# A change to a kernel

A Trainium2 kernel in Tile. Each change is traced through the code before it is run; then its result is given, and at the end why.

## The inputs

From the reference program:

~~~python
D_MODEL = 1024
BATCH = 1
SEQ = 2048
DEPTH = 2
N_MIXERS = 2
RMS_EPS = 1e-6
LN_EPS = 1e-5
CHUNK = 128
A_WIDTH = 2 * D_MODEL
A_GROUPS = 8
A_GROUP_DIM = A_WIDTH // A_GROUPS
B_WIDTH = 3 * D_MODEL // 2
B_HEADS = 12
B_HEAD_DIM = B_WIDTH // B_HEADS
CONV_WIDTH = 4
RG_C = 8.0
N_A_LAYERS = (DEPTH + 1) // 2
N_B_LAYERS = DEPTH // 2
kernel_name = "hybrid_sgu_rglru_trunk"
_drawn_inputs = setup_inputs
def setup_inputs(seed: int = 0) -> dict:
    key = jax.random.key(seed)
    ks = jax.random.split(key, 20)
    f32 = jnp.float32
    x = jax.random.normal(ks[0], (BATCH, SEQ, D_MODEL), f32)
    norm_w = 1.0 + 0.05 * jax.random.normal(ks[1], (DEPTH, D_MODEL), f32)
    a_w_in = jax.random.normal(ks[2], (N_A_LAYERS, D_MODEL, 3 * A_WIDTH), f32) * D_MODEL ** -0.5
    a_ln_w = 1.0 + 0.05 * jax.random.normal(ks[3], (N_A_LAYERS, A_WIDTH), f32)
    a_ln_b = 0.02 * jax.random.normal(ks[4], (N_A_LAYERS, A_WIDTH), f32)
    a_w_s = jax.random.normal(ks[5], (N_A_LAYERS, A_GROUPS, CHUNK, CHUNK), f32) * CHUNK ** -0.5
    a_b_s = 1.0 + 0.05 * jax.random.normal(ks[6], (N_A_LAYERS, A_GROUPS, CHUNK), f32)
    a_w_out = jax.random.normal(ks[7], (N_A_LAYERS, A_WIDTH, D_MODEL), f32) * A_WIDTH ** -0.5
    b_w_in = jax.random.normal(ks[8], (N_B_LAYERS, D_MODEL, 2 * B_WIDTH), f32) * D_MODEL ** -0.5
    b_conv_w = jax.random.normal(ks[9], (N_B_LAYERS, CONV_WIDTH, B_WIDTH), f32) * CONV_WIDTH ** -0.5
    b_conv_b = 0.02 * jax.random.normal(ks[10], (N_B_LAYERS, B_WIDTH), f32)
    b_gate_a_w = jax.random.normal(ks[11], (N_B_LAYERS, B_HEADS, B_HEAD_DIM, B_HEAD_DIM), f32) * B_HEAD_DIM ** -0.5
    b_gate_a_b = 0.02 * jax.random.normal(ks[12], (N_B_LAYERS, B_WIDTH), f32)
    b_gate_x_w = jax.random.normal(ks[13], (N_B_LAYERS, B_HEADS, B_HEAD_DIM, B_HEAD_DIM), f32) * B_HEAD_DIM ** -0.5
    b_gate_x_b = 0.02 * jax.random.normal(ks[14], (N_B_LAYERS, B_WIDTH), f32)
    a_c = jax.random.uniform(ks[15], (N_B_LAYERS, B_WIDTH), f32, minval=0.9, maxval=0.999)
    a0 = a_c ** (1.0 / RG_C)
    b_lambda = jnp.log(a0) - jnp.log1p(-a0)
    b_w_out = jax.random.normal(ks[16], (N_B_LAYERS, B_WIDTH, D_MODEL), f32) * B_WIDTH ** -0.5
    norm_f_w = 1.0 + 0.05 * jax.random.normal(ks[17], (D_MODEL,), f32)
    return {
        "x": x, "norm_w": norm_w,
        "a_w_in": a_w_in, "a_ln_w": a_ln_w, "a_ln_b": a_ln_b,
        "a_w_s": a_w_s, "a_b_s": a_b_s, "a_w_out": a_w_out,
        "b_w_in": b_w_in, "b_conv_w": b_conv_w, "b_conv_b": b_conv_b,
        "b_gate_a_w": b_gate_a_w, "b_gate_a_b": b_gate_a_b,
        "b_gate_x_w": b_gate_x_w, "b_gate_x_b": b_gate_x_b,
        "b_lambda": b_lambda, "b_w_out": b_w_out,
        "norm_f_w": norm_f_w,
    }
def setup_inputs(seed=0):
    import zlib
    import numpy as np
    out = dict(_drawn_inputs(seed))
    spreads = {}
    factors = {'a_ln_w': 4.599,
     'a_ln_b': 22.41,
     'a_b_s': 2.999,
     'b_gate_a_b': 55.233,
     'b_gate_x_b': 27.137}
    for name, (base, spread) in spreads.items():
        noise = np.random.default_rng([zlib.crc32(name.encode()), seed]).standard_normal(out[name].shape)
        drawn = base * np.exp(spread * noise) if base else spread * noise
        out[name] = __import__('jax').numpy.asarray(drawn.astype(out[name].dtype))
    for name, factor in factors.items():
        out[name] = (out[name] * factor).astype(out[name].dtype)
    return out
~~~

## The kernel

This version passes the check below. Parts that the changes do not touch are left out, as marked.

~~~python
from contextlib import ExitStack
import numpy as np
import concourse.bass as bass
import concourse.tile as tile
from concourse import mybir
from concourse._compat import with_exitstack
F32 = mybir.dt.float32
F32R = mybir.dt.float32r
AF = mybir.ActivationFunctionType
ALU = mybir.AluOpType
P = 128
D = 1024
S = 2048
AW = 2048
BW = 1536
NH = 12
T = 512
TB = 2 * T
NB = S // TB
RMS_EPS = 1e-6
LN_EPS = 1e-5
C_NA, C_NB, C_NF = 0, 8, 16
C_LNW, C_LNB = 24, 40
C_CW, C_CB = 56, 104
C_GA, C_GX, C_LAM = 116, 128, 140
# ... lines 26 to 37 stand in the diff
    wops = ctx.enter_context(tc.tile_pool(name="wops", bufs=8))
    raws = ctx.enter_context(tc.tile_pool(name="raws", bufs=4))
    smp = ctx.enter_context(tc.tile_pool(name="smp", bufs=2))
    work = ctx.enter_context(tc.tile_pool(name="work", bufs=12))
    pjp = ctx.enter_context(tc.tile_pool(name="pjp", bufs=3, space=bass.MemoryType.PSUM))
    pbp = ctx.enter_context(tc.tile_pool(name="pbp", bufs=2, space=bass.MemoryType.PSUM))
    def pj(name):
        return pjp.tile([P, 2, T], F32, tag="pj", name=name)
    def pb(name):
        return pbp.tile([P, T], F32, tag="pb", name=name)
    def wk(name):
        return work.tile([P, 1032], F32, tag="wk", name=name)[:, :TB].rearrange(
            "p (a t) -> p a t", a=2
        )
    def sm(name, tag="sm"):
        return smp.tile([P, T], F32, tag=tag, name=name)
    def split(dst, src):
        nc.scalar.copy(dst[:, 0], src)
        nc.vector.tensor_tensor(dst[:, 1], src, dst[:, 0].bitcast(F32), ALU.subtract)
    saved = {}
    made = []
    def wop(name):
        return wops.tile([P, 2, T], F32R, tag="wop", name=name)
    def prep_v(i, c):
        st = {}
        def load(k):
            def f():
                st[k] = raws.tile([P, 2, T], F32, tag="raw", name=f"rv{i}_{c}_{k}")
                nc.sync.dma_start(
                    st[k], WV[c * 8 + 2 * k : c * 8 + 2 * k + 2].rearrange("k p t -> p k t")
                )
            return f
        def make(kt):
            def f():
                t = wop(f"wv{i}_{c}_{kt}")
                split(t, st[kt // 2][:, kt % 2, :])
                return t
            return f
        return [((i, "v", c, kt), make(kt), load(kt // 2) if kt % 2 == 0 else None)
                for kt in range(8)]
# ... lines 78 to 84 stand in the diff
                nc.sync.dma_start(st[h], WI[m, h])
        def make(p):
            def f():
                lf, rt = st[0], st[1]
                if p == 1:
# ... lines 90 to 109 stand in the diff
                    saved[m, p] = tc.dram_tile([P, 2, T], F32, name=f"keep{m}_{p}")
                    nc.sync.dma_start(saved[m, p], t.bitcast(F32))
# ... lines 112 to 125 stand in the diff
            st[0] = raws.tile([P, 2, T], F32, tag="raw", name=f"rg{i}_{b}")
            nc.sync.dma_start(st[0][:, 0], WG[b])
        def make():
            t = wop(f"wg{i}_{b}")
            split(t, st[0][:, 0])
            return t
        return [((i, "g", b), make, load)]
    def woven(items, more={}):
        out, prev = [], None
        for k, it in enumerate([*items, None]):
            o = {key[2]: (key, f, load) for key, f, load in it} if it else {}
            for p in (1, -4, 5, -3, 6, 2, 7):
                if p > 0 and it:
                    out.append(o[p])
                if p < 0 and prev:
                    out.append(prev[-p])
                out += more.get((k, p), [])
            prev = o
# ... lines 144 to 150 stand in the diff
        for c in range(4):
            units = prep_v(i, c)
            if i == 0 and c > 0:
                more = ahead.pop(0) + ahead.pop(0)
                for kt in range(8):
                    stream.append(units[kt])
                    stream += more[2 * kt : 2 * kt + 2]
            else:
# ... lines 159 to 179 stand in the diff
    at = {}
    for k, (key, _, _) in enumerate(stream):
        if key is not None:
            at[key] = len(at)
    loads, makes = [0, 0], [0, 0]
    def advance(c, n, f):
        while c[0] < len(stream) and c[1] <= n:
            key, make, load = stream[c[0]]
            f(key, make, load)
            c[0] += 1
            c[1] += key is not None
    def take(key):
        def load(key, make, load):
            if load is not None:
                load()
        def make(key, make, load):
            t = make()
            if key is not None:
                ready[key] = t
        advance(loads, at[key] + FAR, load)
        advance(makes, at[key] + LOOK, make)
        return ready.pop(key)
    def mm3(out, sh, sl, mh, ml, first, last):
        for n, (s, m) in enumerate(((sh, mh), (sh, ml), (sl, mh))):
            nc.tensor.matmul(
                out, lhsT=s, rhs=m, start=first and n == 0, stop=last and n == 2,
                skip_group_check=True,
            )
    pp = const.tile([P, N_PAR], F32, name="pp")
    nc.sync.dma_start(pp, par)
    def col(c):
        return pp[:, c : c + 1]
    ones = const.tile([P, P], F32, name="ones")
    eps = const.tile([P, 2], F32, name="eps")
    halo = const.tile([P, NH, 3], F32, name="halo")
    state = const.tile([P, NH], F32, name="state")
    c8 = const.tile([P, NH], F32, name="c8")
    c8n = const.tile([P, NH], F32, name="c8n")
    nc.gpsimd.memset(ones, 1.0)
    warm = pb("warm")
    for _ in range(10):
# ... lines 221 to 224 left out
    nc.gpsimd.memset(state, 0.0)
    sgu = {}
    def setup_sgu():
        wc = wk("wcT0")
        wcv = wc.rearrange("p a t -> p (a t)").rearrange("p (g t) -> p g t", t=P)
        nc.sync.dma_start(wcv, wsT)
# ... lines 231 to 234 left out
        bsb = wk("bsb")
        nc.sync.dma_start(bsb.rearrange("p a t -> p (a t)"), bs.broadcast_to([P, 1024]))
        bsv = bsb.rearrange("p a (g t) -> p (a g) t", t=P)
        rs = pj("rs")
        for h in range(2):
            nc.tensor.matmul(
                rs[:, h, :], lhsT=ones, rhs=wcv[:, 4 * h : 4 * h + 4, :], start=True, stop=True
            )
        rsv = rs.rearrange("p a (g t) -> p (a g) t", t=P)
        b2 = [wk(f"bias2_{h}") for h in range(2)]
        for j in range(16):
            nc.vector.scalar_tensor_tensor(
                b2[j // 8].rearrange("p a (g t) -> p (a g) t", t=P)[:, j % 8, :],
                rsv[:, j // 2, :], col(C_LNB + j), bsv[:, j // 2, :], ALU.mult, ALU.add,
            )
        sgu[0] = (wc, *b2)
        sgu["d"] = [tc.dram_tile([P, 2, T], F32, name=f"sgud{k}") for k in range(3)]
        for d, t in zip(sgu["d"], sgu[0]):
            nc.sync.dma_start(d, t)
    def load_sgu(i):
        ts = [wk(f"sgu{i}_{k}") for k in range(3)]
        for d, t in zip(sgu["d"], ts):
            nc.sync.dma_start(t, d)
        sgu[i] = tuple(ts)
    def setup_lru():
        lam = pp[:, C_LAM : C_LAM + NH]
# ... lines 261 to 263 left out
        nc.scalar.activation(e, e, AF.Exp, scale=-1.0)
# ... lines 265 to 278 left out
        nc.scalar.activation(m, x, AF.Identity, bias=eps[:, e : e + 1], scale=scale)
# ... lines 280 to 284 left out
    class Norm:
        def __init__(self, name):
            self.name, self.acc, self.n = name, None, 0
        def add(self, t, eng=nc.vector):
            for kk in range(2):
                if self.acc is None:
                    self.acc = sm(f"sa_{self.name}", "acc")
                    nc.scalar.activation(self.acc, t[:, kk, :], AF.Square)
                else:
                    q = sm(f"sq_{self.name}_{self.n}")
                    nc.scalar.activation(q, t[:, kk, :], AF.Square)
                    eng.tensor_tensor(self.acc, self.acc, q, ALU.add)
                self.n += 1
        def finish(self, r):
            st = pb(f"st_{self.name}")
            nc.tensor.matmul(st, lhsT=ones, rhs=self.acc, start=True, stop=True)
            rsqrt(r, st, sm(f"nm_{self.name}"), self.acc, 1.0 / D, 0)
# ... lines 302 to 305 left out
    QUADS = [(a, th, g) for g in range(2) for th in range(2) for a in range(2)]
# ... lines 307 to 314 left out
    def top(name):
        return tops.tile([P, 2, 2, T], F32R, tag="top", name=name)
    def top_of(name, src):
        t = top(name)
        split(t, src)
        return t
    class Sums:
        def __init__(self, name, q, have=None):
            self.name, self.q, self.o = name, q, dict(have or {})
        def make(self, *ps):
# ... lines 325 to 340 left out
    class Pair:
        def __init__(self, i, m, tp, outs, c21, finish):
            self.i, self.m, self.tp, self.outs = i, m, tp, outs
            self.c21, self.finish = c21, finish
            self.id = f"{i}_{m}"
        def mm(self, p, out, first):
            w = take((self.i, self.m, p))
            for n in range(4):
                ws = slice(n * P, (n + 1) * P)
                t = self.tp[n // 2][p]
                mm3(
                    out, w[:, 0, ws], w[:, 1, ws], t[:, 0, n % 2, :], t[:, 1, n % 2, :],
                    first and n == 0, n == 3,
                )
# ... lines 355 to 379 left out
    def run_pairs(pairs, hooks):
# ... lines 381 to 398 left out
    def out_round(i, m0, tp, x, after=None, orders=(MADE, MADE)):
        for g in range(2):
            acc = {}
            def mm(p, out, first):
                w = take((i, m0 + g, p))
                for n in range(2):
                    for kk in range(2):
                        ws = slice((2 * n + kk) * P, (2 * n + kk + 1) * P)
                        mm3(
                            out[:, n], w[:, 0, ws], w[:, 1, ws], tp[p][:, 0, kk, :],
                            tp[p][:, 1, kk, :], first and kk == 0, kk == 1,
                        )
# ... lines 411 to 421 left out
    def load_y(i, name, yd):
        q = []
        for a in range(2):
            t = tops.tile([P, 2, 2, T], F32, tag="top", name=f"{name}_{a}")
            nc.sync.dma_start(t, yd[a].rearrange("h p k t -> p h k t"))
            q.append(t)
        return Sums(name, {(a, th): q[a][:, th] for a in range(2) for th in range(2)}).make(*USED)
    def y_tile(name):
        return tc.dram_tile([2, 2, P, 2, T], F32, name=name)
    def spill_y(yd, j, a, t):
        nc.sync.dma_start(yd[a].rearrange("h p k t -> p h k t")[:, :, j % 2, :], t)
    def a_values(i, bt, step):
        vd = [tc.dram_tile([8, P, T], F32, name=f"vd{i}_{c}") for c in range(4)]
        stats = const.tile([P, 8, 4, 6], F32, tag="bn", name=f"bn{i}")
        def mm(c, kt, w, tt, out):
            n, a = kt // 2, kt % 2
            b = bt[a, tt // 4][n // 2]
            ts = slice((tt % 4) * P, (tt % 4 + 1) * P)
            mm3(
                out, b[:, 0, n % 2, ts], b[:, 1, n % 2, ts], w[:, 0], w[:, 1], kt == 0, kt == 7
            )
# ... lines 443 to 453 left out
        for th in range(2):
# ... lines 455 to 461 left out
        for c in range(1, 4):
            acc = [pj(f"pv{i}_{c}_{k}") for k in range(3)]
            last = [pb(f"pv{i}_{c}_{k}") for k in range(3, 5)]
            for kt in range(8):
                wt = take((i, "v", c, kt))
                for tt in range(8):
                    out = acc[tt // 2][:, tt % 2] if tt < 6 else last[tt - 6]
                    mm(c, kt, wt, tt, out)
# ... lines 470 to 472 left out
            evict(c, 6, last)
# ... lines 474 to 476 left out
        rs = const.tile([P, 3, 8], F32, tag="rstd", name=f"rstd{i}")
        rsqrt(rs[:, 0], mv[:, :, 1], rs[:, 1], rs[:, 2], 1.0, 1)
        return vd, mv, rs[:, 0]
    def a_gates(i, tp, values):
        vd, mv, rstd = values
        wc, *b2 = sgu[i]
        wcv = wc.rearrange("p a t -> p (a t)").rearrange("p (g t) -> p g t", t=P)
        yd = [y_tile(f"ya{i}_{r}") for r in range(4)]
        u, v, s = {}, {}, {}
        def load_v(j):
            v[j] = []
            for th in range(2):
                t = wk(f"vl{i}_{j}_{th}")
# ... lines 490 to 494 left out
                for n in range(4):
                    tt = 4 * th + n
                    nc.vector.tensor_scalar(
                        tv[:, n], tv[:, n], mv[:, tt, 0:1], rstd[:, tt : tt + 1],
                        ALU.subtract, ALU.mult,
                    )
                v[j].append(tv)
        def spatial(j, cc):
            t = wk(f"sp{i}_{j}_{cc}")
            bias = b2[j // 4].rearrange("p a (g t) -> p (a g) t", t=P)
            k = (2 * j + cc) % 8
            for th in range(2):
                pS = pb(f"ps{i}_{j}_{cc}{th}")
# ... lines 508 to 512 left out
                nc.vector.scalar_tensor_tensor(
                    t[:, th].rearrange("p (n t) -> p n t", t=P),
                    pS.rearrange("p (n t) -> p n t", t=P), col(C_LNW + 2 * j + cc),
                    bias[:, k : k + 1, :].broadcast_to([P, 4, P]), ALU.mult, ALU.add,
                )
            nc.vector.tensor_tensor(u[j][cc], u[j][cc], t, ALU.mult)
        def outs(name):
            return lambda: (wk(f"{name}a"), wk(f"{name}b"))
        def act(f):
            return lambda dst, src: nc.scalar.activation(dst, src, f)
        def end_u(j):
            def f(oa, ob):
                nc.scalar.activation(oa, oa, AF.Gelu_apprx_tanh)
                nc.scalar.activation(ob[:, 1], ob[:, 1], AF.Gelu_apprx_tanh)
                u[j] = (oa, ob)
            return f
        def end_g(j):
            def f(oa, ob):
                nc.scalar.activation(ob[:, 1], ob[:, 1], AF.Silu)
                nc.scalar.activation(oa, oa, AF.Silu)
                for cc, t in ((1, ob), (0, oa)):
                    nc.vector.tensor_tensor(u[j][cc], u[j][cc], t, ALU.mult)
                    spill_y(yd[j // 2], j, cc, u[j][cc])
            return f
        pairs, hooks = [], {}
        load_v(0)
        for j in range(8):
            pairs.append(Pair(
                i, I_UG + 2 * j, tp, outs(f"u{i}_{j}"), act(AF.Gelu_apprx_tanh), end_u(j)
            ))
            pairs.append(Pair(
                i, I_UG + 2 * j + 1, tp, outs(f"g{i}_{j}"), act(AF.Silu), end_g(j)
            ))
            k = 2 * j + 1
            hooks[k, 4] = [lambda j=j: spatial(j, 0)]
            hooks[k, 6] = [lambda j=j: spatial(j, 1)]
            if j < 7:
                hooks[k, 6].append(lambda j=j: load_v(j + 1))
# ... lines 551 to 564 stand in the diff
            for k in range(3):
                nc.vector.scalar_tensor_tensor(
                    xf, xb[:, k : k + TB], col(C_CW + 4 * n + k), xf, ALU.mult, ALU.add
                )
            self.ch = work.tile([P, 2, T], F32R, tag="wk", name=f"xch{self.id}")
# ... lines 570 to 670 stand in the diff
                t = x[a, th, g]
                for kk in range(2):
                    c = C_NF + 4 * g + 2 * kk + a
                    nc.vector.scalar_tensor_tensor(
                        t[:, kk], t[:, kk], col(c), rb, ALU.mult, ALU.mult
                    )
                nc.sync.dma_start(ov[g, a][:, :, span(i, th)], t)
    class Half:
        def __init__(self, i, th):
            self.i, self.th, self.x = i, th, {}
        def load(self, in_tops=False):
            i, th = self.i, self.th
            if not in_tops:
                self.x = load_x(i, th, "xa")
                return
            for g in range(2):
                t = tops.tile([P, 2, 2, T], F32, tag="top", name=f"xt{i}_{g}")
                for a in range(2):
                    nc.sync.dma_start(t[:, a], xv[g, a][:, :, span(i, th)])
                    self.x[a, th, g] = t[:, a]
        def norm(self, eng=nc.vector):
            i, th = self.i, self.th
            nm = Norm(f"a{i}_{th}")
            for g in range(2):
                for a in range(2):
                    nm.add(self.x[a, th, g], eng)
            self.r = sm(f"ra{i}_{th}", "rb")
            nm.finish(self.r)
        def scale(self):
            for g in range(2):
                for a in range(2):
                    t = self.x[a, self.th, g]
                    for kk in range(2):
                        c = C_NA + 4 * g + 2 * kk + a
                        nc.vector.scalar_tensor_tensor(
                            t[:, kk], t[:, kk], col(c), self.r, ALU.mult, ALU.mult
                        )
        def split(self, bt):
            for g in range(2):
                for a in range(2):
                    bt.setdefault((a, self.th), []).append(
                        top_of(f"b{self.i}_{a}{self.th}{g}", self.x[a, self.th, g])
                    )
    first = Half(0, 0)
    first.load()
    first.norm()
    first.scale()
    bt = {}
    first.split(bt)
    second = Half(0, 1)
    pending = []
    for i in range(NB):
        tpa = {}
        def step(c, kt):
            if c > 0:
                return
            if kt == 0:
                if i == 0:
                    second.load(True)
                    second.norm()
                    second.scale()
                second.split(bt)
            if kt in (1, 3) and pending:
                pending.pop(0)()
            if kt in (8, 12):
                g = (kt - 8) // 4
                have = {1: bt[0, 0][g], 2: bt[1, 0][g], 3: bt[1, 1][g]}
                hx = first.x | second.x
                q = {(a, th): hx[a, th, g] for a in range(2) for th in range(2)}
                tpa[g] = Sums(f"ha{i}_{g}", q, have)
                tpa[g].make(*((5, 6, 7, 4) if g == 0 else (5,)))
            if kt == 14:
                if i == 0:
                    setup_sgu()
                    setup_lru()
                else:
                    load_sgu(i)
        values = a_values(i, bt, step)
        tpa[1].make(6, 7, 4)
        yd = a_gates(i, [tpa[0].o, tpa[1].o], values)
        x = {}
        tp = load_y(i, f"ya{i}_0", yd[0])
        for th in range(2):
# ... lines 754 to 814 stand in the diff
                r = sm(f"rf{i}_{th}", "rb")
# ... lines 816 to 849 stand in the diff
    def outs(w):
        r = w.shape[0] // 512
        v = w.reshape(r, 2, 2, P, 2, 2, 2, P)
# ... lines 853 to 865 stand in the diff
    import concourse.bacc as bacc
    from concourse.bass_utils import run_bass_kernel_spmd
    def cols(a):
        return np.asarray(a).reshape(-1, P).T
    conv = np.asarray(b_conv_w)[0].reshape(4, NH, P).transpose(2, 1, 0).reshape(P, 4 * NH)
    par = np.concatenate(
        [
            cols(norm_w[0]), cols(norm_w[1]), cols(norm_f_w), cols(a_ln_w[0]), cols(a_ln_b[0]),
            conv, cols(b_conv_b[0]), cols(b_gate_a_b[0]), cols(b_gate_x_b[0]), cols(b_lambda[0]),
# ... lines 875 to 887 stand in the diff
        "in_bs": np.asarray(a_b_s)[0].reshape(1, 1024),
    }
    arrays = {k: np.ascontiguousarray(a) for k, a in arrays.items()}
    nc = bacc.Bacc("TRN2", target_bir_lowering=False, num_devices=1, dynamic_dma_scratch_size=1024)
    args = [
        nc.dram_tensor(k, a.shape, mybir.dt.from_np(a.dtype), kind="ExternalInput").ap()
        for k, a in arrays.items()
    ]
    args.append(nc.dram_tensor("outT", (D, S), F32, kind="ExternalOutput").ap())
    with tile.TileContext(nc) as tc:
        trunk(tc, *args)
    r = run_bass_kernel_spmd(nc, [arrays], core_ids=[0])
    return np.ascontiguousarray(r.results[0]["outT"].T)[None]
~~~

## The check

Each version is built for the chip and then run in the instruction-level simulator with its race detector on. The run must end, and the outputs must be finite and agree with the reference within bounds. A version can fail by a data race, a semaphore race, a deadlock, NaN or inf, wrong values, a read of memory that it has not written, or a refusal by the build. The simulator fills memory that was never written with NaN and refuses most reads of bytes that still belong to an earlier tile. Tile gives a tile its slot at its first write; tiles of one tag take their slots in the order in which the code first writes them, while other ready work may be reordered; a deadlock over slots is found when the kernel is built.

## Change 1, to the kernel above

~~~diff
--- before.py
+++ after.py
@@ -26,12 +26,11 @@
 N_PAR = 152
 MADE = (1, 5, 6, 2, 7, 3, 4)
 USED = (1, 5, 6, 2, 7, 4, 3)
-I_UG, I_AO, I_BI, I_BO = 0, 16, 24, 36
-N_ITEMS = 42
-EARLY = range(I_BI, I_BI + 4)
-ENDS = (1, 6, 2, 7, 4, 5, 3)
+I_UG, I_AO = 0, 16
+N_ITEMS = 24
+AG = ((0, 0), (1, 0), (0, 1), (1, 1))
 @with_exitstack
-def trunk(ctx: ExitStack, tc: tile.TileContext, xT, WI, WV, WG, par, wsT, bs, outT):
+def trunk(ctx: ExitStack, tc: tile.TileContext, xT, WI, WV, WB, WO, WG, par, wsT, bs, outT):
     nc = tc.nc
     const = ctx.enter_context(tc.tile_pool(name="const", bufs=1))
     tops = ctx.enter_context(tc.tile_pool(name="tops", bufs=14))
@@ -78,7 +77,6 @@
     def prep_item(i, m, keep=False, use=True):
         st = {}
         tag = f"{i}_{m}" if use else f"c{m}"
-        eng = nc.vector if use else nc.gpsimd
         def load():
             for h in range(2):
                 st[h] = raws.tile([P, 2, T], F32, tag="raw", name=f"raw{tag}_{h}")
@@ -90,20 +88,20 @@
                     src = lf[:, 0]
                 elif p == 5:
                     src = st["s"] = sm(f"s{tag}")
-                    eng.tensor_tensor(src, rt[:, 0], rt[:, 1], ALU.add)
+                    nc.vector.tensor_tensor(src, rt[:, 0], rt[:, 1], ALU.add)
                 elif p == 6:
                     src = st["s"]
-                    eng.tensor_tensor(src, src, lf[:, 0], ALU.subtract)
+                    nc.vector.tensor_tensor(src, src, lf[:, 0], ALU.subtract)
                 elif p == 2:
                     src = lf[:, 1]
                 elif p == 7:
                     src = rt[:, 0]
-                    eng.tensor_tensor(src, lf[:, 0], src, ALU.subtract)
+                    nc.vector.tensor_tensor(src, lf[:, 0], src, ALU.subtract)
                 elif p == 4:
                     src = rt[:, 1]
                 else:
                     src = lf[:, 1]
-                    eng.tensor_tensor(src, src, st["s"], ALU.subtract)
+                    nc.vector.tensor_tensor(src, src, st["s"], ALU.subtract)
                 t = wop(f"w{tag}_{p}")
                 split(t, src)
                 if keep:
@@ -112,14 +110,26 @@
                 return t
             return f
         return [((i, m, p), make(p), load if p == 1 else None) for p in MADE]
-    def load_item(i, m, order=MADE):
+    def load_item(i, m):
         def make(p):
             def f():
                 t = wop(f"w{i}_{m}_{p}")
                 nc.sync.dma_start(t.bitcast(F32), saved[m, p])
                 return t
             return f
-        return [((i, m, p), make(p), None) for p in order]
+        return [((i, m, p), make(p), None) for p in MADE]
+    def prep_two(keys, name, src):
+        st = {}
+        def load():
+            st[0] = raws.tile([P, 2, T], F32, tag="raw", name=f"r{name}")
+            nc.sync.dma_start(st[0], src)
+        def make(k):
+            def f():
+                t = wop(f"w{name}_{k}")
+                split(t, st[0][:, k])
+                return t
+            return f
+        return [(key, make(k), load if k == 0 else None) for k, key in enumerate(keys)]
     def prep_g(i, b):
         st = {}
         def load():
@@ -144,7 +154,7 @@
         return out
     ahead = [
         [(None, f, load) for _, f, load in prep_item(0, m, keep=True, use=False)]
-        for m in [*range(I_AO, I_BI), *range(I_BO, N_ITEMS), *EARLY]
+        for m in range(I_AO, N_ITEMS)
     ]
     stream = []
     for i in range(NB):
@@ -159,21 +169,33 @@
                 stream += units
         more = {}
         if i == 0:
-            for k in (0, 2, 4, 5, 6, 7, 8, 9, 10, 12, 13, 14):
+            for k in (0, 4):
                 n = ahead.pop(0)
                 more |= {(k, 6): n[:3], (k, 2): n[3:6], (k, 7): n[6:]}
         stream += woven([prep_item(i, m) for m in range(I_UG, I_AO)], more)
-        for m in range(I_AO, I_BI):
+        for m in range(I_AO, N_ITEMS):
             stream += load_item(i, m)
-        stream += woven(
-            [
-                prep_item(i, m, keep=True) if i == 0 and m not in EARLY else load_item(i, m)
-                for m in range(I_BI, I_BO)
-            ],
-            {(2 * b + 1, 2): prep_g(i, b) for b in range(6)},
-        )
-        for m in range(I_BO, N_ITEMS):
-            stream += load_item(i, m, ENDS if (i, m) == (NB - 1, N_ITEMS - 1) else MADE)
+        for n in range(NH):
+            tile_x, tile_g = (
+                prep_two([(i, "b", n, z, u) for u in range(2)], f"b{i}_{n}{z}", WB[n, z])
+                for z in range(2)
+            )
+            if n == 0:
+                stream += [tile_x[0], tile_g[0], tile_x[1], tile_g[1]]
+                continue
+            stream += tile_x
+            if n % 2 == 1:
+                stream += prep_g(i, n // 2)
+            stream += tile_g
+        for a, g in AG:
+            for r in range(2):
+                stream += prep_two(
+                    [(i, "o", r, a, g, kk) for kk in range(2)], f"o{i}_{r}{a}{g}", WO[r, g, a]
+                )
+        for a, g in AG:
+            stream += prep_two(
+                [(i, "o", 2, a, g, kk) for kk in range(2)], f"o{i}_2{a}{g}", WO[2, g, a]
+            )
     assert not ahead
     LOOK, FAR = 4, 8
     ready = {}
@@ -551,14 +573,21 @@
         run_pairs(pairs, hooks)
         return yd
     class Head:
-        def __init__(self, i, n):
+        def __init__(self, i, n, gw, yd):
             self.i, self.n, self.id = i, n, f"{i}_{n}"
-        def conv(self, xb):
+            self.gw, self.yd = gw, yd
+        def flat(self, t):
+            return t.rearrange("p a t -> p (a t)")
+        def conv(self, px, rb):
             n = self.n
+            xb = work.tile([P, 1032], F32, tag="wk", name=f"xb{self.id}")
+            nc.vector.tensor_tensor(
+                xb[:, 3 : 3 + TB].rearrange("p (a t) -> p a t", a=2), px, rb, ALU.mult
+            )
             nc.gpsimd.tensor_copy(xb[:, 0:3], halo[:, n, :])
             nc.gpsimd.tensor_copy(halo[:, n, :], xb[:, TB : TB + 3])
             xc = self.xc = wk(f"xc{self.id}")
-            xf = xc.rearrange("p a t -> p (a t)")
+            xf = self.flat(xc)
             nc.scalar.activation(
                 xf, xb[:, 3 : 3 + TB], AF.Identity, bias=col(C_CB + n), scale=col(C_CW + 4 * n + 3)
             )
@@ -570,101 +599,119 @@
             self.cl = work.tile([P, 2, T], F32R, tag="wk", name=f"xcl{self.id}")
             nc.scalar.copy(self.ch, xc)
             nc.vector.tensor_tensor(self.cl, xc, self.ch.bitcast(F32), ALU.subtract)
-        def gates(self, th, w):
+        def silu(self, pg, rb):
+            self.sg = wk(f"sg{self.id}")
+            nc.vector.tensor_tensor(self.sg, pg, rb, ALU.mult)
+            nc.scalar.activation(self.sg, self.sg, AF.Silu)
+        def gates(self):
             n = self.n
-            if th == 0:
-                self.r = wk(f"r{self.id}")
-                self.gi = wk(f"gi{self.id}")
-            for g, dst, c in ((0, self.r, C_GA), (1, self.gi, C_GX)):
-                ps = pb(f"pg{self.id}_{g}{th}")
+            if n % 2 == 0:
+                self.gw[0] = take((self.i, "g", n // 2))
+            w = self.gw[0]
+            ps = [pj(f"pr{self.id}"), [pb(f"pi{self.id}{th}") for th in range(2)]]
+            for g in range(2):
                 o = (2 * (n % 2) + g) * P
-                mm3(
-                    ps, w[:, 0, o : o + P], w[:, 1, o : o + P], self.ch[:, th], self.cl[:, th],
-                    True, True,
-                )
-                nc.scalar.activation(dst[:, th], ps, AF.Sigmoid, bias=col(c + n))
-        def rest(self, sg, yd):
-            n = self.n
-            r, gi = self.r, self.gi
-            nc.vector.tensor_tensor(gi, gi, self.xc, ALU.mult)
-            a, q = wk(f"a{self.id}"), wk(f"q{self.id}")
-            nc.scalar.activation(a, r, AF.Exp, scale=c8[:, n : n + 1])
+                for th in range(2):
+                    mm3(
+                        ps[g][:, th] if g == 0 else ps[g][th], w[:, 0, o : o + P],
+                        w[:, 1, o : o + P], self.ch[:, th], self.cl[:, th], True, True,
+                    )
+            self.r, self.gi = wk(f"r{self.id}"), wk(f"gi{self.id}")
+            nc.scalar.activation(self.r, ps[0], AF.Sigmoid, bias=col(C_GA + n))
+            for th in range(2):
+                nc.scalar.activation(self.gi[:, th], ps[1][th], AF.Sigmoid, bias=col(C_GX + n))
+        def decay(self):
+            n, r, q = self.n, self.r, self.xc
+            nc.vector.tensor_tensor(self.gi, self.gi, self.xc, ALU.mult)
+            self.a = wk(f"a{self.id}")
+            nc.scalar.activation(self.a, r, AF.Exp, scale=c8[:, n : n + 1])
             nc.scalar.activation(r, r, AF.Tanh, scale=c8n[:, n : n + 1])
-            nc.scalar.activation(q, a, AF.Square)
+            nc.scalar.activation(q, self.a, AF.Square)
             nc.vector.scalar_tensor_tensor(r, q, 1.0, r, ALU.add, ALU.mult)
+        def scan(self):
+            n, gi = self.n, self.gi
+            r, a, q, g = (self.flat(t) for t in (self.r, self.a, self.xc, gi))
             nc.scalar.activation(r, r, AF.Sqrt)
-            nc.vector.tensor_tensor(gi, gi, r, ALU.mult)
-            qf, af, gf = (t.rearrange("p a t -> p (a t)") for t in (q, a, gi))
-            nc.vector.tensor_tensor_scan(
-                qf, af, gf, state[:, n : n + 1], ALU.mult, ALU.add
-            )
-            nc.gpsimd.tensor_copy(state[:, n : n + 1], qf[:, TB - 1 : TB])
-            nc.vector.tensor_tensor(sg, q, sg, ALU.mult)
-            spill_y(yd, n // 2, n % 2, sg)
-    def b_branch(i, tp, rb, tail, norm, finish):
+            nc.vector.tensor_tensor(g, g, r, ALU.mult)
+            nc.vector.tensor_tensor_scan(q, a, g, state[:, n : n + 1], ALU.mult, ALU.add)
+            nc.gpsimd.tensor_copy(state[:, n : n + 1], q[:, TB - 1 : TB])
+            nc.vector.tensor_tensor(self.sg, self.xc, self.sg, ALU.mult)
+            spill_y(self.yd[n // 4], n // 2, n % 2, self.sg)
+    def b_branch(i, hb, rb, hooks):
         yd = [y_tile(f"yb{i}_{r}") for r in range(3)]
-        xb, sg = {}, {}
-        heads = [Head(i, n) for n in range(NH)]
         gw = {}
-        def outs_x(b):
-            def f():
-                full = [
-                    work.tile([P, 1032], F32, tag="wk", name=f"xb{i}_{b}{h}") for h in range(2)
-                ]
-                xb[b] = full
-                return tuple(
-                    t[:, 3 : 3 + TB].rearrange("p (a t) -> p a t", a=2) for t in full
-                )
-            return f
-        def outs_g(b):
-            return lambda: (wk(f"sga{i}_{b}"), wk(f"sgb{i}_{b}"))
-        def c21(dst, src):
-            nc.vector.tensor_tensor(dst, src, rb[:, 0], ALU.mult)
-        def end_x(b):
-            def f(oa, ob):
-                nc.vector.tensor_tensor(oa, oa, rb, ALU.mult)
-                heads[2 * b].conv(xb[b][0])
-                nc.vector.tensor_tensor(ob[:, 1], ob[:, 1], rb[:, 1], ALU.mult)
-            return f
-        def end_g(b):
-            def f(oa, ob):
-                nc.vector.tensor_tensor(oa, oa, rb, ALU.mult)
-                nc.vector.tensor_tensor(ob[:, 1], ob[:, 1], rb[:, 1], ALU.mult)
-                nc.scalar.activation(oa, oa, AF.Silu)
-                nc.scalar.activation(ob, ob, AF.Silu)
-                sg[b] = (oa, ob)
-            return f
-        def gate(n, th):
-            def f():
-                if n % 2 == 0 and th == 0:
-                    gw[n // 2] = take((i, "g", n // 2))
-                heads[n].gates(th, gw[n // 2])
-            return f
-        def rest(n):
-            return lambda: heads[n].rest(sg[n // 2][n % 2], yd[n // 4])
-        pairs, hooks = [], {}
-        for b in range(6):
-            pairs.append(Pair(i, I_BI + 2 * b, tp, outs_x(b), c21, end_x(b)))
-            pairs.append(Pair(i, I_BI + 2 * b + 1, tp, outs_g(b), c21, end_g(b)))
-            a = 2 * b
-            last = b == 5
-            second = lambda a=a: heads[a + 1].conv(xb[a // 2][1])
-            if not last:
-                k = 2 * b + 2
-                for n, fs in (
-                    ((k - 1, 5), [second]), ((k, 3), [gate(a, 0)]), ((k, 4), [gate(a, 1), rest(a)]),
-                    ((k + 1, 0), [gate(a + 1, 0)]), ((k + 1, 1), [gate(a + 1, 1), rest(a + 1)]),
-                ):
-                    hooks.setdefault(n, []).extend(fs)
+        heads = [Head(i, n, gw, yd) for n in range(NH)]
+        def proj(out, n, z, us=(0, 1)):
+            for u in us:
+                w = take((i, "b", n, z, u))
+                for a, th in ((0, 0), (1, 1), (0, 1), (1, 0)):
+                    t = hb[a, th, u]
+                    for kk in range(2):
+                        o = (2 * kk + a) * P
+                        mm3(
+                            out[:, th], w[:, 0, o : o + P], w[:, 1, o : o + P], t[:, 0, kk],
+                            t[:, 1, kk], u == 0 and a == th and kk == 0,
+                            u == 1 and a != th and kk == 1,
+                        )
+        def after(n, k):
+            for f in hooks.get((n, k), ()):
+                f()
+        for n in range(NH):
+            px = pj(f"px{i}_{n}")
+            if n == 0:
+                pg = pj(f"pg{i}_{n}")
+                for u in range(2):
+                    proj(px, n, 0, (u,))
+                    proj(pg, n, 1, (u,))
+                after(0, 0)
             else:
-                tail.extend((
-                    [gate(a, 0)], [gate(a, 1)], [rest(a), second], [gate(a + 1, 0)],
-                    [gate(a + 1, 1), rest(a + 1)],
-                ))
-        hooks.setdefault((0, 2), []).append(norm)
-        hooks.setdefault((0, 4), []).append(finish)
-        run_pairs(pairs, hooks)
-        return yd
+                proj(px, n, 0)
+                heads[n - 1].gates()
+            heads[n].conv(px, rb)
+            if n > 0:
+                heads[n - 1].decay()
+                pg = pj(f"pg{i}_{n}")
+                proj(pg, n, 1)
+            heads[n].silu(pg, rb)
+            if n > 0:
+                heads[n - 1].scan()
+            after(n, 1)
+        return yd, heads[-1]
+    def load_yb(i, r, yd):
+        out = {}
+        for a in range(2):
+            t = tops.tile([P, 2, 2, T], F32, tag="top", name=f"yr{i}_{r}{a}")
+            nc.sync.dma_start(t, yd[r][a].rearrange("h p k t -> p h k t"))
+            for th in range(2):
+                out[a, th] = top_of(f"yb{i}_{r}{a}{th}", t[:, th])
+        return out
+    def b_out(i, rs, y, x, hooks, halves=False):
+        w = {}
+        def mm(r, a, g, th, out):
+            for kk in range(2):
+                if (r, a, g, kk) not in w:
+                    w[r, a, g, kk] = take((i, "o", r, a, g, kk))
+                t = w[r, a, g, kk]
+                for j in range(4):
+                    yt = y[r][j % 2, th]
+                    o = j * P
+                    mm3(
+                        out[:, kk], t[:, 0, o : o + P], t[:, 1, o : o + P], yt[:, 0, j // 2],
+                        yt[:, 1, j // 2], r == rs[0] and j == 0, r == rs[-1] and j == 3,
+                    )
+        groups = [[(a, g, th)] for th in range(2) for a, g in AG] if halves else [
+            [(a, g, th) for th in range(2)] for a, g in AG
+        ]
+        for k, group in enumerate(groups):
+            out = {q: pj(f"po{i}_{rs[0]}{k}{q[2]}") for q in group}
+            for r in rs:
+                for q in group:
+                    mm(r, *q, out[q])
+            for a, g, th in group:
+                t = x[a, th, g]
+                nc.vector.tensor_tensor(t, t, out[a, g, th], ALU.add)
+            for f in hooks.get(k, ()):
+                f()
     def store(i, th, x, rb):
         for g in range(2):
             for a in range(2):
@@ -754,61 +801,50 @@
             x.update(load_x(i, th, "x"))
         xd = {k: tc.dram_tile([P, 2, T], F32, name=f"xd{i}_{k[0]}{k[1]}{k[2]}") for k in QUADS}
         nm = [Norm(f"b{i}_{th}") for th in range(2)]
-        q = {0: {}, 1: {}}
-        sb = {g: Sums(f"hb{i}_{g}", q[g]) for g in range(2)}
-        def ready_b(g, a, th):
+        hb = {}
+        def ready_b(g, a, th, i=i, x=x, xd=xd, nm=nm, hb=hb):
             def f():
                 t = x[a, th, g]
                 nc.sync.dma_start(xd[a, th, g], t)
-                q[g][a, th] = wk(f"hq{i}_{a}{th}{g}")
+                o = hb[a, th, g] = top(f"hb{i}_{a}{th}{g}")
                 for kk in range(2):
-                    c = C_NB + 4 * g + 2 * kk + a
-                    nc.scalar.activation(q[g][a, th][:, kk], t[:, kk], AF.Copy, scale=col(c))
-            return f
-        def make_b(g, *ps):
-            return lambda: sb[g].make(*ps)
-        def norm_b(g, eng):
-            def f():
-                for th in range(2):
-                    for a in range(2):
-                        nm[th].add(x[a, th, g], eng)
+                    w = col(C_NB + 4 * g + 2 * kk + a)
+                    nc.scalar.activation(o[:, 0, kk], t[:, kk], AF.Copy, scale=w)
+                    nc.vector.scalar_tensor_tensor(
+                        o[:, 1, kk], t[:, kk], w, o[:, 0, kk].bitcast(F32), ALU.mult, ALU.subtract
+                    )
+                nm[th].add(t)
             return f
         after = {
-            (0, 4): [ready_b(0, a, th) for a, th in ((0, 0), (0, 1), (1, 1), (1, 0))],
-            (1, 1): [make_b(0, 1)],
-            (1, 5): [make_b(0, 5), norm_b(0, nc.gpsimd)],
-            (1, 6): [make_b(0, 6)],
-            (1, 2): [make_b(0, 2), ready_b(1, 0, 0)],
-            (1, 7): [make_b(0, 7), ready_b(1, 1, 1), make_b(1, 1)],
-            (1, 3): [make_b(0, 4), make_b(0, 3), ready_b(1, 0, 1), make_b(1, 5)],
-            (1, 4): [ready_b(1, 1, 0), make_b(1, 6, 2, 7, 4, 3)],
+            (g, p): [ready_b(g, a, th)]
+            for g in range(2)
+            for p, a, th in ((2, 0, 0), (7, 1, 1), (3, 0, 1), (4, 1, 0))
         }
         for r in range(4):
             out_round(i, I_AO + 2 * r, tp, x, after if r == 3 else None)
             if r < 3:
                 tp = load_y(i, f"ya{i}_{r + 1}", yd[r + 1])
-        rb = wk(f"rbb{i}")
+        rb = tops.tile([P, 2, 2, T], F32, tag="top", name=f"rbb{i}")[:, 0]
         def finish_b():
             for th in range(2):
                 nm[th].finish(rb[:, th])
-        tail = []
-        yd = b_branch(i, [sb[0].o, sb[1].o], rb, tail, norm_b(1, nc.vector), finish_b)
+        y = {}
+        def get_y(r, i=i, y=y):
+            def f():
+                y[r] = load_yb(i, r, yd)
+            return f
+        yd, tail = b_branch(i, hb, rb, {(0, 0): [finish_b]})
+        y[0] = load_yb(i, 0, yd)
         x = {}
-        tp = load_y(i, f"yb{i}_0", yd[0])
-        for f in tail[0] + tail[1]:
-            f()
-        def reload(g):
-            for k in QUADS:
-                if k[2] == g:
+        last = i == NB - 1
+        nf = [Norm(f"f{i}_{th}") for th in range(2)]
+        def reload(*keys, i=i, x=x, xd=xd):
+            def f():
+                for k in keys:
                     x[k] = wk(f"xr{i}_{k[0]}{k[1]}{k[2]}")
                     nc.sync.dma_start(x[k], xd[k])
-        reload(0)
-        for f in tail[2] + tail[3] + tail[4]:
-            f()
-        reload(1)
-        nf = [Norm(f"f{i}_{th}") for th in range(2)]
-        last = i == NB - 1
-        def add_f(g, a, th):
+            return f
+        def add_f(a, g, th, nf=nf, x=x):
             return lambda: nf[th].add(x[a, th, g])
         def end_f(th, i=i, x=x, nf=nf):
             def f():
@@ -816,34 +852,36 @@
                 nf[th].finish(r)
                 store(i, th, x, r)
             return f
-        QS = ((0, 0), (1, 0), (0, 1), (1, 1))
-        for r in range(3):
-            after = {}
-            if r == 2:
-                after[0, 4] = [add_f(0, *k) for k in QS]
-                if last:
-                    after[1, 2] = [add_f(1, 0, 0)]
-                    after[1, 4] = [add_f(1, 1, 0)]
-                    after[1, 5] = [end_f(0), add_f(1, 1, 1)]
-                    after[1, 3] = [add_f(1, 0, 1), end_f(1)]
-                else:
-                    after[1, 4] = [add_f(1, *k) for k in QS]
-                    first, second, bt = Half(i + 1, 0), Half(i + 1, 1), {}
-                    first.load()
-                    second.load(True)
-                    first.norm(nc.gpsimd)
-                    second.norm(nc.gpsimd)
-                    first.scale()
-                    first.split(bt)
-                    second.scale()
-            out_round(i, I_BO + 2 * r, tp, x, after, (MADE, ENDS if last and r == 2 else MADE))
-            if r < 2:
-                tp = load_y(i, f"yb{i}_{r + 1}", yd[r + 1])
+        def end_tail(tail=tail):
+            tail.gates()
+            tail.decay()
+            tail.scan()
+        y[1] = load_yb(i, 1, yd)
+        for a, g in AG:
+            for th in range(2):
+                reload((a, th, g))()
+        hooks = {0: [end_tail], 1: [get_y(2)]}
+        if not last:
+            first, second, bt = Half(i + 1, 0), Half(i + 1, 1), {}
+            hooks[2] = [first.load, lambda: second.load(True)]
+            hooks[3] = [lambda: first.norm()]
+        b_out(i, (0, 1), y, x, hooks)
+        if last:
+            hooks = {k + 4 * th: [add_f(a, g, th)] for th in range(2) for k, (a, g) in enumerate(AG)}
+            hooks[4].append(end_f(0))
+            hooks[7].append(end_f(1))
+        else:
+            hooks = {k: [add_f(a, g, th) for th in range(2)] for k, (a, g) in enumerate(AG)}
+            for k, f in (
+                (0, first.scale), (0, lambda: first.split(bt)), (1, lambda: second.norm()),
+                (2, second.scale),
+            ):
+                hooks[k].append(f)
+        b_out(i, (2,), y, x, hooks, last)
         if not last:
             pending = [end_f(0), end_f(1)]
 def pack(a_w_in, a_w_out, b_w_in, b_gate_a_w, b_gate_x_w, b_w_out):
     win, wout = a_w_in[0], a_w_out[0]
-    bin_, bout = b_w_in[0], b_w_out[0]
     def quarters(w):
         m = w.shape[1] // 256
         return w.reshape(4, 2, P, m, 2, P).transpose(3, 4, 2, 1, 0, 5).reshape(m, 2, P, 2, 512)
@@ -853,13 +891,17 @@
         return v.transpose(0, 4, 6, 3, 2, 5, 1, 7).reshape(2 * r, 2, P, 2, 512)
     u, g = quarters(win[:, :AW]), quarters(win[:, 2 * AW :])
     ug = np.stack([u, g], 1).reshape(16, 2, P, 2, 512)
-    bx, bg = quarters(bin_[:, :BW]), quarters(bin_[:, BW:])
-    bi = np.stack([bx, bg], 1).reshape(12, 2, P, 2, 512)
-    items = np.concatenate([ug, outs(wout), bi, outs(bout)], 0)
+    items = np.concatenate([ug, outs(wout)], 0)
+    wb = b_w_in[0].reshape(2, 4, P, 2, NH, P).transpose(4, 3, 2, 0, 1, 5)
+    wo = b_w_out[0].reshape(3, 4, P, 2, 2, 2, P).transpose(0, 3, 5, 2, 4, 1, 6)
+    wb, wo = (np.ascontiguousarray(w) for w in (wb, wo))
     wv = win[:, AW : 2 * AW].reshape(8, P, 4, 512).transpose(2, 0, 1, 3).reshape(32, P, 512)
     gates = np.stack([b_gate_a_w[0], b_gate_x_w[0]], 1)
     gates = gates.reshape(6, 2, 2, P, P).transpose(0, 3, 1, 2, 4)
-    return items, wv, np.ascontiguousarray(gates).reshape(6, P, 512)
+    return (
+        items, wv, wb.reshape(NH, 2, P, 2, 512), wo.reshape(3, 2, 2, P, 2, 512),
+        np.ascontiguousarray(gates).reshape(6, P, 512),
+    )
 def kernel(x, norm_w, a_w_in, a_ln_w, a_ln_b, a_w_s, a_b_s, a_w_out,
            b_w_in, b_conv_w, b_conv_b, b_gate_a_w, b_gate_a_b,
            b_gate_x_w, b_gate_x_b, b_lambda, b_w_out, norm_f_w):
@@ -875,13 +917,15 @@
         ],
         1,
     )
-    items, values, gates = pack(
+    items, values, wb, wo, gates = pack(
         *(np.asarray(a) for a in (a_w_in, a_w_out, b_w_in, b_gate_a_w, b_gate_x_w, b_w_out))
     )
     arrays = {
         "in_xT": np.asarray(x)[0].T,
         "in_w": items,
         "in_v": values,
+        "in_wb": wb,
+        "in_wo": wo,
         "in_g": gates,
         "in_par": par,
         "in_wsT": np.asarray(a_w_s)[0].transpose(2, 0, 1),
~~~

### Trace

1. The diff, hunk by hunk.
 - Constants: `N_ITEMS = 24`, `AG` added; `trunk` gains `WB`, `WO`.
 - `prep_item` uses the Vector engine only; `prep_two` is new (tags raw, wop); `load_item` loses `order`.
 - `ahead` covers items 16 to 23; the stream order is rewritten for heads and output weights.
 - `Head` takes `gw`, `yd`; `conv`, `silu`, `gates`, `decay`, `scan` use tags wk, pj, pb. `b_branch` uses plain matmuls.
 - `load_yb` and `b_out` are new (tags top, pj).
 - Main loop: `hb` of eight top tiles, `rb` moved from wk to top, reloads of x moved, hooks for the tail and the next block's norms (tags wk, acc, sm, rb).
 - Host: `pack` returns `wb`, `wo`; two new inputs.

2. Host layouts. `b_w_in[0]` is 1024 x 3072; reshape (2,4,P,2,12,P) holds 1024 x 3072. Transpose (4,3,2,0,1,5) gives [n, z, row, u, 4, P], so `WB[n, z]` is [128,2,512]. Slice `o = (2 * kk + a) * P` is row block 4u+2kk+a, the same index as `C_NB + 4 * g + 2 * kk + a`. `wo` gives [r,g,a,P,kk,4,P], and j indexes head 4r+j; `spill_y(self.yd[n // 4], n // 2, n % 2, ...)` puts head j at a=j%2, k=(j//2)%2, which `y[r][j % 2, th]` with `j // 2` reads. These agree.

3. Stream counts. `ahead` has 8 items; value columns c=1,2,3 pop 6, and `for k in (0, 4)` pops 2, so `assert not ahead` holds. Head 0 order is x0, g0, x1, g1, which `proj(px, n, 0, (u,))`, `proj(pg, n, 1, (u,))` takes. For n=1 the gate weight follows both x tiles, and `gates()` of head 0 takes it after `proj(px, 1, 0)`. For n=11 the weight for b=5 is taken by head 10, and the tail head reuses `self.gw[0]`. Keys match.

4. PSUM. Do the two bank halves of `px` lose a sum? Each `out[:, th]` is 512 fp32, one bank. Order is (0,0),(1,1),(0,1),(1,0): start falls on a==th, kk=0 of u=0, once per half and first in it; stop on a!=th, kk=1 of u=1. The Trainium skill's PSUM page states that a `first_mm` clears a whole bank's bits on the written quadrants; each bank here has one group. Three pj slots hold at most px, pr and then pg, with px read by `conv` before pg is opened. This closes.

5. Tops in the branch. In round r=3, seven `tp` tiles plus the eight `hb` tiles exceed 14, but the fifth hb tile is requested at (1,2), by which time `tp` entries 1, 5, 6, 2 have met their last use in the MADE order. `rb` makes nine afterwards. No shortage is seen there.

6. Steady head, wk tag, 12 slots (`bufs=12`). During trip n=5, head 4 holds xc, ch, cl, sg, then r, gi, a; head 5 takes xb, xc, ch, cl, sg. ch and cl of head 4 end with its gate matmuls, and xb ends in `conv`. At the most crowded point, head 4 has xc, sg, r, gi, a and head 5 xc, ch, cl, sg, plus a passing xb: 10. Fits.

7. The tail head, wk tag. Is there room for head 11 once x is reloaded? `b_branch` ends with head 11 having run only `conv` and `silu`: live are xc, ch, cl, sg (xb is done). That is 4.
 Next, before `b_out`, this runs: `for a, g in AG: for th in range(2): reload((a, th, g))()`, each with `x[k] = wk(f"xr...")` and a DMA into it, the first write. Eight tiles: 4 + 8 = 12, all slots taken.
 Then `hooks = {0: [end_tail], ...}` runs `tail.gates()`: after the matmuls ch and cl are finished, so r and gi take their slots. Live: 8 x tiles, xc, sg, r, gi = 12.
 Then `tail.decay()`: `self.a = wk(f"a{self.id}")`, written by `nc.scalar.activation(self.a, r, AF.Exp, ...)`. This is a thirteenth.

8. Can any of the twelve be released without `a`?
 - xc: `q = self.xc`, written by the Square of `self.a` and read in `scan`, so it needs a.
 - r: read by that Exp and again in `scan`; it needs a.
 - gi: last read by `tensor_tensor_scan(q, a, g, ...)`; it needs a.
 - sg: multiplied by the scan's result and spilled; it needs a.
 - x tiles: all eight receive a second addition in `b_out(i, (2,), ...)`, then `add_f` and `store` read them. The r=2 matmuls need `y[2] = load_yb(i, 2, yd)`, which reads yd[2], written by head 11's `spill_y` after `scan`. They need a.
 No slot is ever freed: a waits on x, x waits on y[2], y[2] waits on a. Could the scheduler delay a reload instead? First writes of a tag keep the code's order, and all eight reloads come before r, gi and a. Skipping is therefore excluded, and the cycle stands for i=0 already.

9. Norm accumulators, for i=0 (`NB` = 2, so `last` is false). `smp` has 2 slots per tag. In the second `b_out`, hook 0 opens `nf[0].acc` and `nf[1].acc`. Hook 1 appends `second.norm()`, whose `Norm` opens a third "acc". The two nf accumulators end only in `end_f`, held in `pending` until the next block. `rf0` shares the tag "rb" and comes after `second.r`, which needs the third acc. Also, the second norm's two first `q` tiles would hold both "sm" slots ahead of the hook 2 additions of nf. This is a second cycle over slots, independent of step 8.

10. Weighing. Steps 2 to 6 close. Steps 7 and 8 show a shortage of one wk slot that holds on every schedule, and step 9 shows another on acc. Slots are assigned when the kernel is built, so the failure precedes any simulated value; no race or wrong number would be met first. The forecast is a deadlock over tile slots, first at `self.a` of head 11 in the first block.

Verdict before the run: it deadlocks (chance of passing: 3 in 100).

### Result

The version deadlocked.

~~~text
DeadlockException: Deadlock detected!
Tile a0_11_7342 (needed by I-7343, InstActivation from kernel.py::627) is waiting for a slot of tag 'wk' of pool 'work' (bufs=12); all of that tag's slots are held by gi0_11_7337, r0_11_7336, sg0_11_7148, xc0_11_7076, xr0_000_7189, xr0_001_7197, xr0_010_7191, xr0_011_7199, xr0_100_7193, xr0_101_7201, xr0_110_7195, xr0_111_7203.
Tile wv1_0_0_7963 (needed by I-7964, InstTensorCopy from kernel.py::54) is waiting for a slot of tag 'wop' of pool 'wops' (bufs=8); all of that tag's slots are held by wo0_200_0_7619, wo0_200_1_7634, wo0_201_0_7768, wo0_201_1_7783, wo0_210_0_7675, wo0_210_1_7690, wo0_211_0_7858, wo0_211_1_7873.
Tile po0_211_7855 (needed by I-7888, InstMatmult from kernel.py::226) is waiting for a slot of tag 'pj' of pool 'pjp' (bufs=3); all of that tag's slots are held by po0_200_7764, po0_201_7765, po0_210_7854.
Tile rv1_1_0_8116 (needed by I-8117, InstDMACopy from kernel.py::65) is waiting for a slot of tag 'raw' of pool 'raws' (bufs=4); all of that tag's slots are held by rv1_0_0_7766, rv1_0_1_7856, rv1_0_2_7961, rv1_0_3_8041.
If the tiles on a line above must be live at the same time, raise bufs= for their tag or give some of them another tag.
  line 941, in kernel: with tile.TileContext(nc) as tc:
~~~

## Trying a fix

Steps 7 and 8 found this: a0_11 is the thirteenth wk tile, behind gi0_11, r0_11, sg0_11, xc0_11 and eight xr0 tiles in bufs=12. The wop, pj and raw lines follow from it. Step 9's acc cycle, absent from the message, is mended too.

~~~diff
--- before.py
+++ after.py
@@ -858,12 +858,12 @@
             tail.scan()
         y[1] = load_yb(i, 1, yd)
-        for a, g in AG:
+        for a, g in AG[:3]:
             for th in range(2):
                 reload((a, th, g))()
-        hooks = {0: [end_tail], 1: [get_y(2)]}
+        hooks = {0: [end_tail, reload((1, 0, 1), (1, 1, 1))], 1: [get_y(2)]}
         if not last:
             first, second, bt = Half(i + 1, 0), Half(i + 1, 1), {}
             hooks[2] = [first.load, lambda: second.load(True)]
-            hooks[3] = [lambda: first.norm()]
+            hooks[3] = [lambda: first.norm(), lambda: second.norm()]
         b_out(i, (0, 1), y, x, hooks)
         if last:
@@ -874,5 +874,5 @@
             hooks = {k: [add_f(a, g, th) for th in range(2)] for k, (a, g) in enumerate(AG)}
             for k, f in (
-                (0, first.scale), (0, lambda: first.split(bt)), (1, lambda: second.norm()),
+                (0, first.scale), (0, lambda: first.split(bt)),
                 (2, second.scale),
             ):
~~~

Six reloads plus xc, sg, r, gi and a make 11 of 12 wk slots; the last pair follows the tail and precedes its use in group 3. Both Half norms finish before nf opens its two acc tiles, and their results fill the two rb slots until the scales. The risk is exact counts: 14 tops after second.load, likely 12 wk after first.load, and 8 wop in the last halves. They fit, so a pass is likely. Chance of passing: 83 in 100.

The patched version passed the check.

The run confirms the forecast: with both changes the build finds no deadlock and the check passes; the patched version was not run on a chip. Each hunk was not run alone, so the `acc` mend rests on the count. The patch cures the fault and gives up the early reload of the last x pair and the place of `second.norm()` among the r = 2 products. The 12 after `first.load` rests on left-out `load_x`.

## Why change 1 failed

The rule that decides the case is in the section on the check: first writes of one tag keep the code's order. A tile that comes later in that order cannot free a slot for itself if all holders wait for it.

Before the change the lines kept to this. `reload(0)` brought back four x tiles after `tail[0] + tail[1]`, and `reload(1)` the other four only after `tail[4]`, which ended with the last head's `rest`.

The same rule governs `acc`. Before the change, `first.norm(nc.gpsimd)` and `second.norm(nc.gpsimd)` stood ahead of the r = 2 `out_round`, whose hooks open the `nf` accumulators.

On a chip. The build stops while the instructions are being ordered, so no program exists and nothing reaches a chip.

The trace in hindsight. The forecast was right, and by the true cause. Steps 7 and 8 decided it.

Step 4 is false in "px read by `conv` before pg is opened" for n = 0: there `pg = pj(...)` stands before `heads[n].conv(px, rb)`; only two pj tiles are live, so its conclusion holds.

Step 5 rests on left-out lines of `out_round` for when hooks run.

Step 9 follows from the printed lines: two `acc` slots are held by `nf` until `end_f`, while `second.norm()` needs a third. The message does not reach it, and no run showed it alone. The patched version lacks it, since `second.norm()` now stands in `hooks[3]` of the first `b_out`, before `nf` opens its accumulators.

To carry over. When work is deferred past a block of reloads that share its pool tag, count the slots in first-write order at the deferred work's peak, and ask whether any holder can be freed without that deferred work. Do the same for accumulators kept open across a hook that opens another of their tag.
